# A change to a kernel

A Trainium2 kernel in Tile. Each change is traced through the code before it is run; then its result is given, and at the end why.

## The inputs

From the reference program:

~~~python
D_MODEL = 1024
BATCH = 1
SEQ = 2048
DEPTH = 1
CHUNK = 64
D_S5 = D_MODEL // 2
D_RWKV = D_MODEL - D_S5
S5_GROUP = 16
S5_GROUPS = D_S5 // S5_GROUP
S5_STATE = 64
RWKV_HEAD = 64
RWKV_HEADS = D_RWKV // RWKV_HEAD
W_RANK = 64
A_RANK = 64
G_RANK = 128
N_RW_COLS = 3 * D_RWKV + W_RANK + A_RANK + G_RANK
N_PROJ = D_S5 + N_RW_COLS
D_FF = 4 * D_MODEL
RMS_EPS = 1e-6
GN_EPS = 64e-5
DT_MIN = 1e-3
DT_MAX = 1e-1
kernel_name = "hymba_s5_rwkv7_sandwich_block"
_first_inputs = setup_inputs
_narrow_inputs = setup_inputs
~~~

The reference program's inputs, by name, type and shape:

~~~text
x: float32 [1, 2048, 1024]
g_pre_mix: float32 [1, 1024]
w_in: float32 [1, 1024, 2304]
s5_lam_re: float32 [1, 32, 64]
s5_lam_im: float32 [1, 32, 64]
s5_log_dt: float32 [1, 32]
s5_b_re: float32 [1, 32, 64, 16]
s5_b_im: float32 [1, 32, 64, 16]
s5_c_re: float32 [1, 32, 16, 64]
s5_c_im: float32 [1, 32, 16, 64]
s5_d: float32 [1, 512]
s5_w_glu: float32 [1, 512, 512]
s5_b_glu: float32 [1, 512]
rw_mu: float32 [1, 1792]
rw_w0: float32 [1, 512]
rw_w_up: float32 [1, 64, 512]
rw_a0: float32 [1, 512]
rw_a_up: float32 [1, 64, 512]
rw_g_up: float32 [1, 128, 512]
rw_k_k: float32 [1, 512]
rw_k_a: float32 [1, 512]
rw_r_k: float32 [1, 8, 64]
rw_gn_w: float32 [1, 512]
rw_gn_b: float32 [1, 512]
w_out: float32 [1, 1024, 1024]
g_post_mix: float32 [1, 1024]
g_pre_mlp: float32 [1, 1024]
w_ff_up: float32 [1, 1024, 4096]
w_ff_down: float32 [1, 4096, 1024]
g_post_mlp: float32 [1, 1024]
~~~

## The kernel

This version passes the check below. Parts that the changes do not touch are left out, as marked.

~~~python
import collections
import heapq
import math
from contextlib import ExitStack
import numpy as np
import concourse.bass as bass
import concourse.tile as tile
from concourse import mybir
F32 = mybir.dt.float32
F32R = mybir.dt.float32r
I32 = mybir.dt.int32
AF = mybir.ActivationFunctionType
ALU = mybir.AluOpType
AX = mybir.AxisListType
PSUM = bass.MemoryType.PSUM
DRAM = bass.MemoryType.DRAM
SEQ, DM, DFF = 2048, 1024, 4096
BLK = 512
NB = SEQ // BLK
HALF = 1024
C64 = 64
NH = 8
RMS_EPS, GN_EPS = 1e-6, 64e-5
E05 = math.exp(-0.5)
PCOL = {}
# ... lines 26 to 30 left out
NPAR = _o
EX_B, EX_RA, EX_RB = -6.610679816538895, 0.004348557921863183, 0.5657593955319018
EX_F, EX_G = -0.04339110492076334, 0.2880761163037704
KC = {"exb": EX_B, "exrb": EX_RB, "exg": EX_G, "one": 1.0}
KCOL = {n: i for i, n in enumerate(KC)}
KCOL["sgn"] = len(KC)
NK = len(KC) + 1
CO = {}
# ... lines 39 to 43 left out
NCON = _o
def constants():
    c = np.zeros((128, NCON), np.float32)
    p = np.arange(128)
    def put(n, v):
        o, w = CO[n]
        c[:, o:o + w] = v
    put("ident", np.eye(128))
    put("ones", 1.0)
    put("bd", (p[:, None] // 64) == (p[None] // 64))
    s = p[:, None] % 64
    t = np.arange(64)[None]
    put("mask", np.concatenate([s < t, s <= t], 1))
    d = np.zeros((8, 65))
    d[:, 0] = 1
    put("d1", d.reshape(1, 520))
    put("i0", np.eye(16).reshape(1, 256))
    kc = np.zeros((128, NK))
    for n, v in KC.items():
        kc[:, KCOL[n]] = v
    kc[:64, KCOL["sgn"]] = 1
    kc[64:, KCOL["sgn"]] = -1
    put("kc", kc)
    return c
MAGIC = 1.5 * 2.0 ** 23
LN2_HI, LN2_LO = 0.693145751953125, 1.4286068203094173e-06
PI2 = 6.28125, 0.0019350051879882812, 3.019916050561733e-07
P2H, P2L = 6.2831854820251465, -1.748455600074497e-07
class Engine:
    def __init__(self, chip, name, eng):
        self.chip, self.name, self.eng = chip, name, eng
    def __getattr__(self, op):
        def f(*args, **kw):
            outs, ins = [], []
            for i, v in enumerate(args):
                if isinstance(v, bass.AP):
                    (ins if i else outs).append(v)
            for k, v in kw.items():
                if isinstance(v, bass.AP):
                    (outs if k in ("out", "accum_out") else ins).append(v)
            if self.chip.peek is not None:
                self.chip.peek.append((self.name, outs, ins))
                return
            getattr(self.eng, op)(*args, **kw)
            self.chip.count(self.name, op, outs, ins, kw)
        return f
class Chip:
    def __init__(self, nc):
        self.nc, self.peek = nc, None
        self.free, self.ready, self.used = collections.defaultdict(float), {}, {}
        for n in ("tensor", "vector", "scalar", "gpsimd", "sync"):
            setattr(self, n, Engine(self, n, getattr(nc, n)))
        self.last, self.cols = 0.0, collections.defaultdict(float)
        self.log, self.label = [], None
    def price(self, e, op, outs, ins, kw):
        n = max(x.free_size() for x in outs[:1] + ins)
        psum = any(x.space == PSUM for x in ins)
        if e == "tensor":
            if op == "transpose":
                return 0.84 * outs[0].free_size()
            n = kw["rhs"].free_size()
            return 0.42 * n if kw["rhs"].dtype == F32R else 1.68 * max(n, kw["lhsT"].free_size())
        if e == "vector":
            if op == "reciprocal":
                return 70 + 6.25 * n
            two = psum or op not in ("tensor_scalar", "tensor_copy", "memset")
            return 66 + (1.04 if two else 0.53) * n
        if e == "scalar":
            return (50 if psum else 93) + 0.835 * n + 90 * isinstance(kw.get("bias", kw.get("scale")), bass.AP)
        if e == "gpsimd":
            return 150.0 * n if kw.get("op") == ALU.pow else 70 + 2.26 * n
        return 470
    TICK, WARM = 10240 / 3, 3060
    def warm(self, t):
        return self.cols[int(t / self.TICK) - 1] >= self.WARM
    def pe(self, t, d, op, outs, ins, kw):
        x = ins[0] if op == "transpose" else kw["rhs"]
        n = x.shape[0] / 128 * (x.free_size() if x.dtype == F32R else (2 if op == "transpose" else 4) * outs[0].free_size())
        rest = 1.0
        while True:
            k = int(t / self.TICK)
            f = d * (1 if self.cols[k - 1] >= self.WARM else 2)
            part = min(rest, max((k + 1) * self.TICK + 0.01 - t, 0.01) / f)
            self.cols[k] += n * part
            t += f * part
            rest -= part
            if rest <= 1e-9:
                return t
    DELAY = {"tensor": 250, "vector": 140, "scalar": 140, "gpsimd": 190, "sync": 150}
    def delay(self, e, w):
        if e == w:
            return 0 if e == "tensor" else 125
        return self.DELAY[e] + (90 if w == "tensor" else 0)
    def count(self, e, op, outs, ins, kw):
        t = self.free[e]
        for x in ins + outs:
            if x.name in self.ready:
                r, w = self.ready[x.name]
                if e != "sync" or w != "sync" or x in ins:
                    t = max(t, r + self.delay(e, w))
        for x in outs:
            if x.name in self.used:
                r, w = self.used[x.name]
                t = max(t, r if w == e else r + self.delay(e, w))
        d = self.price(e, op, outs, ins, kw)
        end = self.pe(t, d, op, outs, ins, kw) if e == "tensor" else t + d
        self.log.append((e, t, end, self.label, self.free[e], [x.name for x in ins]))
        self.free[e] = end
        if e == "sync":
            n = outs[0].nbytes
            end += 1700 + (n() if callable(n) else n) / 350
        for x in ins:
            if x.name not in self.used or self.used[x.name][0] < end:
                self.used[x.name] = (end, e)
        for x in outs:
            self.ready[x.name] = (max(end, self.ready.get(x.name, (0,))[0]), e)
        if e != "sync":
            self.last = max(self.last, end)
class K:
    def __init__(self, tc, a, out, dbg=None):
        self.tc, self.nc, self.a, self.out = tc, Chip(tc.nc), a, out
        self.dbg = dbg or {}
        self.ctx = ExitStack()
        self.eq, self.done, self.closed = [], {}, set()
        self.kept = [[self.w_loads(), 0.0, 5.3, None], [self.w_splits(), 0.0, 5.6, None]]
    def mark(self, label):
        self.nc.label = label
        if hasattr(self, "marks"):
            self.marks.append((label, int(self.tc.nc.cur_bb.bb.instructions[-1].name.split("-")[1])))
    def pool(self, name, bufs=1, space=None, ctx=None):
        kw = {} if space is None else {"space": space}
        return (ctx or self.ctx).enter_context(self.tc.tile_pool(name=name, bufs=bufs, **kw))
    def tt(self, *shape, ring="t"):
        pool, bufs, width, live = self.rings[ring]
        while True:
            busy = set()
            for e in self.eq:
                busy |= e[3] | e[4]
            for n in list(live):
                if n in self.closed and n not in busy:
                    live.discard(n)
            if len(live) < bufs:
                break
            yield "poll"
        x = pool.tile([128, width], F32, tag=ring, name=ring)
        live.add(x.name)
        n = 1
        for d in shape[1:]:
            n *= d
        x = x[0:shape[0], 0:n]
        if len(shape) == 3:
            x = x.rearrange("p (a b) -> p a b", b=shape[2])
        return x
    def close(self, *xs):
        for x in xs:
            self.closed.add(x.name)
    def t(self, pool, shape, tag, dt=F32, bufs=None):
        kw = {} if bufs is None else {"bufs": bufs}
        return pool.tile(list(shape), dt, tag=tag, name=tag, **kw)
    def setup(self):
        nc, a = self.nc, self.a
        self.cp = self.pool("const")
        self.wp = self.pool("w", 3)
        self.ap = self.pool("act", 8)
        self.dr = self.pool("dram", space=DRAM)
        con = self.t(self.cp, [128, NCON], "con")
        nc.sync.dma_start(out=con, in_=a["con"])
        self.con = lambda n: con[:, CO[n][0]:CO[n][0] + CO[n][1]]
        self.ident = self.con("ident")
        kc = self.con("kc")
        self.kc = lambda n: kc[:, KCOL[n]:KCOL[n] + 1]
        par = self.t(self.cp, [128, NPAR], "par")
        nc.sync.dma_start(out=par, in_=a["par"])
        self.par = lambda n, j=0: par[:, PCOL[n] + j:PCOL[n] + j + 1]
        self.parw = lambda n, w: par[:, PCOL[n]:PCOL[n] + w]
        d = self.t(self.cp, [128, 40], "der")
        self.der = {}
        o = 0
        for n, src, w, m, b in (("omu", "mu", 14, -1.0, 1.0), ("w0h", "w0", 4, 0.5, 0.0), ("a0h", "a0", 4, 0.5, 0.0),
                                ("kah", "ka", 4, 0.5, 0.0), ("ka1", "ka", 4, -0.5, 1.0), ("bgh", "bglu", 4, 0.5, 0.0)):
            nc.vector.tensor_scalar(out=d[:, o:o + w], in0=self.parw(src, w), scalar1=m, scalar2=b,
                                    op0=ALU.mult, op1=ALU.add)
            self.der[n] = d[:, o:o + w]
            o += w
        self.rstd2 = self.t(self.cp, [128, 16], "rstd2")
        self.hT = self.dbg.get("hT") or self.t(self.dr, [DM, SEQ], "hT")
        self.yT = self.dbg.get("yT") or self.t(self.dr, [512, SEQ], "yT")
        self.uT = self.t(self.dr, [512, 8, SEQ // 8], "uT")
        self.sT = self.dbg.get("sT") or self.t(self.dr, [512, 8, SEQ // 8], "sT")
        self.mixT = [self.t(self.dr, [DM, BLK], f"mixT{b}") for b in range(NB - 1)]
        self.pd = self.t(self.dr, [128, 16, 9, 32], "pd")
        self.tz = [self.t(self.dr, [2, 128, 128], f"tz{i}") for i in range(4)]
        self.s5m = self.t(self.dr, [16, 128, 4, 256], "s5m")
        self.s5c = self.t(self.dr, [16, 128, 2, 256], "s5c")
        self.s5k = self.t(self.cp, [128, 7, 32], "s5k")
        self.s5d = self.t(self.cp, [16, 32], "s5d")
        nc.sync.dma_start(out=self.s5d, in_=a["s5d"])
    def later(self, f, flag=None):
        nc = self.nc
        nc.peek = []
        f()
        ops, nc.peek = nc.peek, None
        ins, outs = ({x.name for o in ops for x in o[i]} for i in (2, 1))
        own = {x.name for x in ops[0][2]} | {x.name for x in ops[0][1]}
        self.eq.append((f, flag, ops[0][0], ins, outs, own))
    def need(self, *flags):
        for flag in flags:
            if flag not in self.done:
                yield flag
    def fire(self, *flags):
        for flag in flags:
            self.done[flag] = self.nc.last
    def bank(self, tag, shape=(128, BLK), flag=None):
        ring, pool, n = self.banks[tag]
        while len(ring) == n and ring[0] not in self.done:
            yield from self.need(ring[0])
        if len(ring) == n:
            ring.popleft()
        ring.append(flag)
        return self.t(pool, shape, tag)
    def elem(self):
        nc = self.nc
        best = None
        pi, po = set(), set()
        for i, (f, flag, e, ins, outs, own) in enumerate(self.eq):
            if i == self.look:
                break
            if not (ins & po or outs & pi or outs & po):
                t = nc.free[e]
                for x in own:
                    if x in nc.ready:
                        t = max(t, nc.ready[x][0] + nc.delay(e, nc.ready[x][1]))
                    if x in outs and x in nc.used and nc.used[x][1] != e:
                        t = max(t, nc.used[x][0] + nc.delay(e, nc.used[x][1]))
                if best is None or t < best[0]:
                    best = (t, i)
            pi |= ins
            po |= outs
        return best
    def merge(self, streams):
        nc = self.nc
        self.waits = []
        t0 = max(nc.free.values()) if self.kept else 0.0
        h = self.kept + [[g, t0, i, None] for i, g in enumerate(streams)]
        while any(x not in self.kept for x in h) or self.eq:
            r = [x for x in h if x[3] is None]
            x = min(r, key=lambda x: (x[1], x[2])) if r else None
            e = self.elem()
            if e and (x is None or e[0] <= x[1]):
                f, flag = self.eq[e[1]][:2]
                del self.eq[e[1]]
                self.mark("elem")
                nc.last = e[0]
# ... lines 297 to 301 left out
            else:
# ... lines 303 to 318 left out
                elif v == "vector":
                    x[1] = max(x[1], nc.free[v])
                elif isinstance(v, bass.AP):
                    x[1] = max(x[1], nc.ready[v.name][0])
                elif v not in self.done:
                    x[3] = v
                    x[1] = nc.last
            for y in h:
                if y[3] is not None and y[3] in self.done:
                    self.waits.append((y[0].__name__, y[3], y[1], max(y[1], self.done[y[3]] + 180)))
                    y[1] = max(y[1], self.done[y[3]] + 180)
                    y[3] = None
    def split(self, hi, lo, src, scale=None, eng=None):
        nc = self.nc
        if scale is None:
            nc.scalar.activation(out=hi, in_=src, func=AF.Copy)
            (eng or nc.vector).tensor_tensor(out=lo, in0=src, in1=hi.bitcast(F32), op=ALU.subtract)
        else:
            nc.scalar.activation(out=hi, in_=src, func=AF.Copy, scale=scale)
            nc.vector.scalar_tensor_tensor(out=lo, in0=src, scalar=scale, in1=hi.bitcast(F32),
                                           op0=ALU.mult, op1=ALU.subtract)
    def w_loads(self):
        for i, src in enumerate(self.wl):
            if i >= 3:
                yield from self.need(("ws", i - 3))
            raw = self.t(self.wp, [128, 4, 128], "raw")
            self.nc.sync.dma_start(out=raw, in_=src)
            self.wraw[i] = raw
            self.fire(("wd", i))
            yield
    def w_splits(self):
        for i in range(len(self.wl)):
            yield from self.need(("wd", i))
            if i >= 3:
                yield from self.need(("wu", i - 3))
            raw = self.wraw.pop(i)
            yield raw
            hi = self.t(self.wp, [128, 4, 128], "whi", F32R)
            lo = self.t(self.wp, [128, 4, 128], "wlo", F32R)
            v, g = self.nc.free["vector"], self.nc.free["gpsimd"]
            self.split(hi, lo, raw, eng=self.nc.vector if self.dyn and v < g + 300 else self.nc.gpsimd)
            self.whl[i] = (hi, lo)
            self.fire(("ws", i))
            yield
    def product(self, ps, act, nw, flag=None, first=None):
        nc = self.nc
        for i in range(nw):
            yield from self.need(("ws", self.wi))
            whi, wlo = self.whl.pop(self.wi)
            for k in range(4):
                if first is not None:
                    yield from self.need(first + (4 * i + k,))
                x = act[4 * i + k]
                f, l = i == 0 and k == 0, i == nw - 1 and k == 3
                nc.tensor.matmul(ps, lhsT=whi[:, k], rhs=x[0], start=f, stop=False)
                yield
# ... lines 375 to 383 left out
    def rstd(self, ss, out, n=DM, eps=RMS_EPS):
        nc = self.nc
        w = ss.shape[1]
        v = self.t(self.sm, [128, w], "rstd_v")
        nc.gpsimd.tensor_scalar(out=v, in0=ss, scalar1=1.0 / n, scalar2=eps, op0=ALU.mult, op1=ALU.add)
        nc.gpsimd.tensor_tensor(out=out, in0=v, in1=self.mhalf[:, 0:w], op=ALU.pow)
    def bcast(self, r4, flag):
        nc = self.nc
        ps = yield from self.bank("gr", flag=flag)
        for tt in range(4):
            dg = self.t(self.sm, [128, 128], "diag", bufs=2)
            nc.vector.tensor_scalar(out=dg, in0=self.ident, scalar1=r4[:, tt:tt + 1], scalar2=None, op0=ALU.mult)
            yield
            nc.tensor.matmul(ps[:, tt * 128:(tt + 1) * 128], lhsT=self.con("ones"), rhs=dg, start=True, stop=True)
        yield
        o = self.t(self.sm, [128, 512], "rbc")
        nc.scalar.copy(o, ps)
        self.fire(flag)
        return o
    def phase1(self, blocks=NB):
        nc, a = self.nc, self.a
        cx = ExitStack()
        with cx:
            self.sm = self.pool("small", 1, ctx=cx)
            self.ep = self.pool("elem", 1, ctx=cx)
            self.rings = {"t": (self.pool("tmp", 12, ctx=cx), 12, 520, set()), "s": (self.pool("s5", 7, ctx=cx), 7, 264, set())}
            self.up = self.pool("unit", 2, ctx=cx)
            self.pmm = self.pool("pmm", 2, PSUM, cx)
            self.pgr = self.pool("pgr", 2, PSUM, cx)
            self.puo = self.pool("puo", 1, PSUM, cx)
            self.ppo = self.pool("ppo", 1, PSUM, cx)
            self.pus = self.pool("pus", 2, PSUM, cx)
            p1 = self.p1 = self.pool("p1c", 1, ctx=cx)
            self.drb = self.pool("drb", 2, DRAM, cx)
            self.banks = {"mm": (collections.deque(), self.pmm, 2), "gr": (collections.deque(), self.pgr, 2)}
            self.look, self.dyn = 12, False
            self.mhalf = self.t(p1, [128, 8], "mhalf")
# ... lines 421 to 445 left out
            for x in self.ybd + [self.ebd, self.gbd, self.e16, self.g16, self.yc] + self.st:
                nc.gpsimd.memset(x, 0.0)
            two = lambda w, ms: [w[m][:, 4 * i:4 * i + 4] for m in ms for i in range(2)]
            self.wl = two(a["w_in"], order)
# ... lines 450 to 462 left out
            if "wn" in self.dbg:
                self.wl = self.wl[:2 * len(order)]
            self.wi, self.wraw, self.whl = 0, {}, {}
            self.units = [dict(b=b, j=j, s=4 * b + j) for b in range(blocks) for j in range(4)]
# ... lines 467 to 469 left out
    def chains(self):
        for u in self.units:
            yield from self.chain(u)
    def norms(self):
        for u in self.units:
            yield from self.gnorm(u)
    def inverses(self):
        for u in self.units:
            yield from self.inverse(u)
    def inputs(self):
        yield from self.first()
        for b in range(1, self.blocks):
            yield from self.need(("ta", 4 * b - 3))
            yield from self.norm(b)
            yield from self.act_split(b)
    def first(self):
        nc, a = self.nc, self.a
        xs = []
        for k in range(8):
            x = yield from self.tt(128, BLK)
            nc.sync.dma_start(out=x, in_=a["xT"][k * 128:(k + 1) * 128, 0:BLK])
            xs.append(x)
        ps = yield from self.bank("gr", (128, 4, 2), ("x0", 0))
        sq = []
        for k in range(8):
# ... lines 495 to 498 left out
            for i in range(4):
                nc.tensor.matmul(ps[:, i, :], lhsT=q[:, 128 * i:128 * i + 128], rhs=self.con("ones")[:, 0:2],
                                 start=k == 0 and i == 0, stop=k == 7, skip_group_check=True)
            self.close(q)
        r4 = self.t(self.sm, [128, 4], "rstdx")
# ... lines 504 to 511 left out
        for k in range(8):
# ... lines 513 to 515 left out
            lo = self.t(self.ap, [128, BLK], "alo", F32R)
            self.split(hi, lo, x, eng=nc.gpsimd if k % 2 else nc.vector)
            act.append((hi, lo))
            self.close(x)
            self.fire(("in", 0, k))
            yield "vector"
    def toks(self):
        for u in self.units:
            yield from self.tok_be(u)
    def preps(self):
        for u in self.units:
            yield from self.prep(u)
    def gramss(self):
        for u in self.units:
            yield from self.grams(u)
    def norm(self, b):
# ... lines 532 to 535 left out
        for q in range(10):
            if q < 8:
                xt = self.t(self.ep, [128, BLK], "xc_", bufs=2)
                r0 = t0 + (q // 2) * 128
                nc.sync.dma_start(out=xt, in_=a["x"][r0:r0 + 128, (q % 2) * 512:(q % 2) * 512 + 512])
# ... lines 541 to 552 left out
    def act_split(self, b):
# ... lines 554 to 557 left out
        def load(k):
            xs[k] = self.t(self.ep, [128, BLK], "xc_", bufs=2)
            nc.sync.dma_start(out=xs[k], in_=a["xT"][k * 128:(k + 1) * 128, t0:t0 + BLK])
        load(0)
        load(1)
        for k in range(8):
            yield from self.need(("act", b - 1, k))
            xc = xs.pop(k)
            yield xc
            nc.vector.scalar_tensor_tensor(out=xc, in0=xc, scalar=self.par("gpm", k), in1=self.rb[b],
                                           op0=ALU.mult, op1=ALU.mult)
            hi = self.t(self.ap, [128, BLK], "ahi", F32R)
            lo = self.t(self.ap, [128, BLK], "alo", F32R)
            self.split(hi, lo, xc, eng=nc.gpsimd if k % 2 else nc.vector)
            act.append((hi, lo))
            if k < 6:
                load(k + 2)
            self.fire(("in", b, k))
            yield "vector"
    def proj(self, flag, last=None, first=None):
        ps = yield from self.bank("mm", flag=flag)
        yield from self.product(ps, self.act, 2, last, first)
        return ps
    def shifted(self, ps, m, flag=None):
        nc = self.nc
# ... lines 583 to 586 left out
        def f1():
            nc.scalar.activation(out=t1, in_=ps, func=AF.Copy, scale=self.der["omu"][:, i:i + 1])
        def f2():
            nc.vector.scalar_tensor_tensor(out=o[:, 1:], in0=ps[:, :BLK - 1], scalar=mu, in1=t1[:, 1:],
                                           op0=ALU.mult, op1=ALU.add)
            nc.vector.scalar_tensor_tensor(out=o[:, 0:1], in0=self.carry[:, i:i + 1], scalar=mu, in1=t1[:, 0:1],
                                           op0=ALU.mult, op1=ALU.add)
            nc.vector.tensor_copy(self.carry[:, i:i + 1], ps[:, BLK - 1:BLK])
        self.later(f1)
        self.later(f2, flag)
        self.close(t1)
        return o
    def rank_up(self, n, p0, pn, x, j, ps):
        whi, wlo = self.lora[n]
        P = slice(p0, p0 + pn)
        for i, (w, y) in enumerate(((whi, x[0]), (wlo, x[0]), (whi, x[1]))):
            self.nc.tensor.matmul(ps, lhsT=w[P, j], rhs=y[P], start=i == 0, stop=i == 2)
    def block(self):
        nc, L = self.nc, self.later
# ... lines 606 to 620 left out
    def tok_be(self, u):
# ... lines 622 to 626 left out
        for q in range(2):
            bet.append(self.t(self.up, [128, 4, 128], "bet", bufs=4))
            ps = yield from self.bank("gr", (128, 4, 128), ("bet", u["s"], q))
            for i in range(4):
# ... lines 631 to 635 left out
    def prep(self, u):
        nc, L = self.nc, self.later
# ... lines 638 to 660 left out
        P = yield from self.tt(128, 8, 65)
        iP = yield from self.tt(128, 8, 64)
        pc = u["pc"] = self.t(up, [64, 2, 8], "pc", bufs=4)
        L(lambda: nc.scalar.activation(out=ta, in_=psa, func=AF.Tanh, scale=0.5, bias=self.der["a0h"][:, j:j + 1]), ("ta", s))
        L(lambda: nc.vector.scalar_tensor_tensor(out=w, in0=th, scalar=EX_F, in1=w, op0=ALU.mult, op1=ALU.add))
        self.close(th)
        L(lambda: (nc.gpsimd.memset(dec[:, :, 0:1], 0.0),
                   nc.scalar.activation(out=dec[:, :, 1:65], in_=ch(w), func=AF.Square, bias=self.kc("exg"))))
        self.close(w)
# ... lines 670 to 743 left out
        nc, L, up = self.nc, self.later, self.up
# ... lines 745 to 832 left out
        def fill16(q):
            for h in range(2):
                for bk in range(2):
                    o = 64 * h + 32 * bk
                    nc.scalar.copy(e16[o:o + 32, :, o + 16:o + 32],
                                   at[q][32 * bk:32 * bk + 32, h, :, 32 * bk + 16:32 * bk + 32])
        def fill32(q):
            for h in range(2):
                nc.scalar.copy(ebd[64 * h:64 * h + 32, :, 64 * h + 32:64 * h + 64], at[q][0:32, h, :, 32:64])
        def transpose():
            xc = self.t(ep, [128, 8, 32], "xc", bufs=2)
            nc.vector.transpose(out=xc.rearrange("p c t -> p (c t)"), in_=yc.rearrange("p c t -> p (c t)"))
            return xc
# ... lines 846 to 852 left out
        def first(q):
            for i in range(4):
                nc.tensor.matmul(po[:, 0, 4 * q + i, :], lhsT=e16[:, i, :], rhs=xc[:, 4 * q + i, 0:16], start=True, stop=True)
        def second(q):
            for i in range(4):
                nc.tensor.matmul(po[:, 1, 4 * q + i, :], lhsT=g16[:, i, :], rhs=yc[:, 4 * q + i, 16:32], start=True, stop=True)
        def move(q):
            for o in range(0, 128, 32):
                nc.scalar.copy(g16[o:o + 32, :, o:o + 16], po[o:o + 32, 0, 4 * q:4 * q + 4])
        def sub(q):
            y = yc[:, 4 * q:4 * q + 4, 16:32]
            nc.vector.tensor_tensor(out=y, in0=y, in1=po[:, 1, 4 * q:4 * q + 4], op=ALU.subtract)
# ... lines 865 to 990 left out
    def s5_params(self):
        nc, a, up = self.nc, self.a, self.up
        v, MUL, ADD, SUB = nc.vector, ALU.mult, ALU.add, ALU.subtract
        W = [self.t(up, [128, 2, 4, 128], "wr", bufs=4).rearrange("p h c t -> p (h c t)") for _ in range(4)]
        R = [m.rearrange("p a b -> p (a b)")[:, 512 * i:512 * i + 512] for m, _ in self.lanes for i in range(2)]
# ... lines 996 to 1002 left out
        def par(*gs):
            gs = list(gs)
            while gs:
                for g in list(gs):
                    try:
                        next(g)
                    except StopIteration:
                        gs.remove(g)
                yield
        def ts(out, x, s1, s2=None, op0=MUL, op1=ADD):
            v.tensor_scalar(out=out, in0=x, scalar1=s1, scalar2=s2, op0=op0, **({} if s2 is None else {"op1": op1}))
        def tt(out, x, y, op):
            v.tensor_tensor(out=out, in0=x, in1=y, op=op)
        def stt(out, x, s, y, op0, op1):
            v.scalar_tensor_tensor(out=out, in0=x, scalar=s, in1=y, op0=op0, op1=op1)
# ... lines 1018 to 1046 left out
        def magnitude():
            tt(x, lr, dt, MUL)
            yield
            yield from exp(mag, em1, x, 22)
# ... lines 1051 to 1126 left out
        def cmul(T, o, n, xr, xi, m):
            A, B = ([y[:, 0:32 * n].rearrange("p (g c) -> p g c", c=n) for y in m])
            b_ = lambda y: y.unsqueeze(2).to_broadcast([128, 32, n])
            (tr, ti) = T
            for out, op, y1, y2 in ((tr, SUB, xr, xi), (ti, ADD, xi, xr)):
                tt(A, tr[:, :, 0:n], b_(y1), MUL)
                tt(B, ti[:, :, 0:n], b_(y2), MUL)
                yield
                tt(out[:, :, o:o + n], A, B, op)
                yield
# ... lines 1137 to 1175 left out
        def powers():
            pf, pr = R[8], R[9]
            F, G = g16(pf), g16(pr)
# ... lines 1179 to 1183 left out
            for e in range(7):
                nc.scalar.copy(G[:, :, e::8], F[:, :, 6 - e::8])
            nc.gpsimd.memset(G[:, :, 7], 1.0)
            nc.gpsimd.memset(G[:, :, 15], 0.0)
            yield
            put(4, pf)
            put(5, pr)
        def rotations():
            tc_, tsn, E = W[1][:, 0:512], W[1][:, 512:1024], R[7]
            CT, ST, EV = g16(tc_), g16(tsn), g16(E)
            nc.gpsimd.memset(CT[:, :, 0], 1.0)
            nc.gpsimd.memset(ST[:, :, 0], 0.0)
            yield
            for i in range(4):
# ... lines 1198 to 1215 left out
            tt(k5[:, 0], m8, m8, MUL)
            nc.gpsimd.memset(EV[:, :, 8:12], 0.0)
            nc.gpsimd.memset(k5[:, 3:5], 0.0)
            yield
            put(8, E)
# ... lines 1221 to 1224 left out
    def s5_setup(self):
        nc = self.nc
        yield from self.need("s5p")
        for p in range(16):
            M = self.lanes[p % 2][0]
            wc, wd, VT, TP = (M[:, i] for i in range(4))
            prm = yield from self.tt(128, 192, ring="s")
            nc.sync.dma_start(out=prm.rearrange("p (e k) -> p e k", e=6), in_=self.pd[:, p, 0:6, :])
            B1, B1s, C1, C2, pf, pr = (prm[:, 32 * e:32 * e + 32].rearrange("p (g k) -> p g k", g=2) for e in range(6))
            yield prm
            V = yield from self.tt(128, 256, ring="s")
# ... lines 1236 to 1241 left out
            def outer(o, x1, y1, x2, y2, op):
                t = yield from self.tt(128, 256, ring="s")
                out, cb, jb = (cj, cb0, jb0) if o is V else (jc, cb1, jb1)
                nc.vector.tensor_tensor(out=out(o), in0=cb(x1), in1=jb(y1), op=ALU.mult)
                nc.gpsimd.tensor_tensor(out=out(t), in0=cb(x2), in1=jb(y2), op=ALU.mult)
                yield
                nc.gpsimd.tensor_tensor(out=o, in0=o, in1=t, op=op)
                self.close(t)
                yield
# ... lines 1251 to 1265 left out
            yield
            kp = yield from self.tt(16, 256, ring="s")
            K = kp.rearrange("p (g t c) -> p g t c", g=2, t=8)
            nc.scalar.copy(K[:, :, 1:8, :], ps[:, :, 1:8, :])
# ... lines 1270 to 1287 left out
    def s5_tables(self):
        nc = self.nc
        yield from self.need("s5p")
        for p in range(16):
            E = yield from self.tt(128, 2, 16, ring="s")
            nc.sync.dma_start(out=E, in_=self.pd[:, p, 8, :].rearrange("p (g k) -> p g k", g=2))
            t = self.lanes[p % 2][1]
            C, S = (t[:, i].rearrange("p (g w) -> p g w", g=2) for i in range(2))
# ... lines 1296 to 1298 left out
            for i in range(3):
                n = 16 << i
                q = yield from self.tt(128, 2, 128, ring="s")
                for g in range(2):
                    nc.scalar.activation(out=q[:, g, 0:n], in_=C[:, g, 0:n], func=AF.Copy, scale=E[:, g, 2 * i:2 * i + 1])
# ... lines 1304 to 1317 left out
    def s5_lane(self, lane):
# ... lines 1319 to 1345 left out
        else:
            yield from self.need(("bet", self.units[-1]["s"], 1))
            m = self.t(self.up, [128, 8, 2, 64], ("kr", "be")[lane - 2], bufs=1).rearrange("p c x t -> p (c x t)")
            m = m.rearrange("p (a b) -> p a b", a=4)
            t = self.t(self.ep, [128, BLK], "xc_", bufs=2).rearrange("p (a b) -> p a b", a=2)
        for p in range(lane, 16, 4):
            yield from self.s5_apply(1, p, m, t, "t")
    def s5_apply(self, hf, p, M, t, ring):
        nc, k5 = self.nc, self.s5k
        wc, wd, VT, TP = (M[:, i] for i in range(4))
        C, S = (t[:, i].rearrange("p (g w) -> p g w", g=2) for i in range(2))
# ... lines 1357 to 1360 left out
        U = yield from self.tt(128, 2, 128, ring=ring)
# ... lines 1362 to 1367 left out
        yield
        x = yield from self.tt(128, 2, 132, ring=ring)
        y = yield from self.tt(128, 2, 132, ring=ring)
        xi, yi = x[:, :, 1:129], y[:, :, 1:129]
        nc.scalar.copy(xi[0:64], ps[64:128])
# ... lines 1373 to 1375 left out
        yield
        nc.gpsimd.tensor_tensor(out=xi, in0=xi, in1=S, op=ALU.mult)
        yield
        nc.vector.tensor_tensor(out=yi, in0=yi, in1=xi, op=ALU.add)
# ... lines 1380 to 1385 left out
        if hf == 0:
            nc.gpsimd.tensor_copy(k5[:, 5, gs], yi[:, :, 127])
        nc.vector.tensor_tensor(out=xi, in0=yi, in1=C, op=ALU.mult)
        nc.scalar.copy(x[:, :, 0], k5[:, 3, gs])
# ... lines 1390 to 1410 left out
    def rwouts(self):
        nc = self.nc
        yield from self.need(*(("act", self.blocks - 1, k) for k in range(8)))
        A = [(self.t(self.ap, [128, BLK], "ahi", F32R), self.t(self.ap, [128, BLK], "alo", F32R)) for _ in range(4)]
        L = self.later
# ... lines 1416 to 1432 left out
    def phase2(self):
        nc = self.nc
        cx = ExitStack()
        with cx:
            self.sm = self.pool("small2", 2, ctx=cx)
            self.look, self.dyn = 40, True
            self.rings = {"t": (self.pool("tmp2", 66, ctx=cx), 66, 512, set())}
            pmm = self.pool("pmm2", 6, PSUM, cx)
            pgr = self.pool("pgr2", 2, PSUM, cx)
            self.banks = {"mm": (collections.deque(), pmm, 6), "gr": (collections.deque(), pgr, 2)}
            self.mhalf = self.t(self.sm, [128, 8], "mhalf", bufs=1)
            nc.vector.memset(self.mhalf, -0.5)
            self.yact, self.mix, self.mixs = ([[] for _ in range(NB)] for _ in range(3))
# ... lines 1446 to 1450 left out
    def hl(self):
        x = yield from self.tt(128, BLK)
        y = yield from self.tt(128, BLK)
        return x, y
    def zfirst(self):
        self.zact, self.z2 = ([[] for _ in range(NB)] for _ in range(2))
        yield from self.need(*(("act", self.blocks - 1, k) for k in range(8)))
        yield from self.need(("s5h", 0), ("s5h", 1))
        for k in range(4):
            hi, lo = (self.t(self.ap, [128, BLK], n, F32R) for n in ("ahi", "alo"))
            yield from self.zin(0, k, hi, lo)
    def s5in(self):
        for b in range(1, NB):
            if b >= 2:
                yield from self.need(("go", b - 2))
            for k in range(4):
                hi, lo = yield from self.hl()
                yield from self.zin(b, k, hi.bitcast(F32R), lo.bitcast(F32R))
    def zin(self, b, k, hi, lo):
        nc, L = self.nc, self.later
# ... lines 1471 to 1483 left out
        if b:
            self.z2[b].append(z)
        else:
            self.close(z)
        self.zact[b].append((hi, lo))
    def rwin(self):
        nc, L = self.nc, self.later
        for b in (NB - 1,):
            yield from self.need(("oo", b - 2))
            for k in range(4):
# ... lines 1494 to 1496 left out
                L(lambda y=y, hi=hi: nc.scalar.activation(out=hi.bitcast(F32R), in_=y, func=AF.Copy))
                L(lambda y=y, hi=hi, lo=lo: nc.gpsimd.tensor_tensor(out=lo.bitcast(F32R), in0=y, in1=hi, op=ALU.subtract),
                  ("rw", b, k))
                self.close(y)
                self.yact[b].append((hi, lo))
                yield
    def dense(self):
        yield from self.glu(0)
        for b in range(NB):
            if b + 1 < NB:
                yield from self.glu(b + 1)
            yield from self.wout(b)
        for hf in range(2):
            for fg in range(16):
                yield from self.ffup(hf, fg)
                if fg:
                    yield from self.ffdown(hf, fg - 1)
            yield from self.ffdown(hf, 15, ((0, 1),) if hf == 0 else ((0,), (1,)))
    def r(self, act):
        return [(x.bitcast(F32R), y.bitcast(F32R)) for x, y in act]
    def glu(self, b):
        nc, L = self.nc, self.later
        yield from self.need(("z", b, 0))
        z2 = self.z2[b]
        if b == 0:
            for hi, lo in self.zact[0]:
                z = yield from self.tt(128, BLK)
                L(lambda z=z, hi=hi, lo=lo: nc.gpsimd.tensor_tensor(out=z, in0=hi.bitcast(F32), in1=lo.bitcast(F32), op=ALU.add))
                z2.append(z)
        f = 1.0 if b else 2.0
        out = []
        for m in range(4):
# ... lines 1529 to 1544 left out
            self.close(th, z)
            out.append((hi, lo))
        if b == NB - 1:
            yield from self.need(("rw", b, 3))
        self.yact[b][0:0] = out
    def wout(self, b):
        nc, L = self.nc, self.later
        sq = yield from self.tt(128, BLK)
        ss = yield from self.tt(128, BLK)
        for m in range(8):
# ... lines 1555 to 1562 left out
            if m == 7:
                self.fire(("oo", b))
                for x in self.yact[b]:
                    self.close(*x)
            self.mix[b].append(mix)
            if b == NB - 1:
                L(lambda ps=ps, mix=mix: nc.scalar.copy(mix, ps), ("out", b, m))
            else:
                L(lambda ps=ps, mix=mix: nc.vector.tensor_tensor(out=mix, in0=mix, in1=ps, op=ALU.add), ("out", b, m))
            d = ss if m == 0 else sq
            L(lambda mix=mix, d=d: nc.scalar.activation(out=d, in_=mix, func=AF.Square), ("mix", b) if m == 0 else None)
            if m:
                L(lambda: nc.vector.tensor_tensor(out=ss, in0=ss, in1=sq, op=ALU.add), ("mix", b, 7) if m == 7 else None)
        self.close(sq)
        self.mixs[b] = ss
    def tsum(self, ss, flag, out):
        nc = self.nc
        ps = yield from self.bank("gr", (128, 4, 2), flag)
        for i in range(4):
            nc.tensor.matmul(ps[:, i, :], lhsT=ss[:, 128 * i:128 * i + 128], rhs=self.con("ones")[:, 0:2], start=True, stop=True)
        yield
        nc.vector.tensor_copy(out, ps[:, :, 0])
        self.fire(flag)
        yield
        self.rstd(out, out)
        yield
    def posts(self):
        nc, L = self.nc, self.later
        for b in range(NB):
            cols = slice(BLK * b, BLK * b + BLK)
            yield from self.need(("mix", b, 7))
            xs = []
            for m in range(8):
                x = yield from self.tt(128, BLK)
                nc.sync.dma_start(out=x, in_=self.a["xT"][128 * m:128 * m + 128, cols])
                xs.append(x)
            ss = self.mixs[b]
            yield 600.0
            r4 = self.t(self.sm, [128, 4], "r4")
            yield from self.tsum(ss, ("ms", b), r4)
            rb = yield from self.bcast(r4, ("mb", b))
            sq = yield from self.hl()
            for m in range(8):
                x, h, q = xs[m], self.mix[b][m], ss if m == 0 else sq[m % 2]
                L(lambda h=h, m=m, rb=rb: nc.vector.scalar_tensor_tensor(out=h, in0=h, scalar=self.par("gpost", m), in1=rb,
                                                                  op0=ALU.mult, op1=ALU.mult))
                L(lambda h=h, x=x: nc.vector.tensor_tensor(out=h, in0=h, in1=x, op=ALU.add))
                L(lambda h=h, m=m, cols=cols: nc.sync.dma_start(out=self.hT[128 * m:128 * m + 128, cols], in_=h))
                L(lambda h=h, q=q: nc.scalar.activation(out=q, in_=h, func=AF.Square))
                self.close(x, h)
                if m:
                    L(lambda q=q, ss=ss: nc.vector.tensor_tensor(out=ss, in0=ss, in1=q, op=ALU.add),
                      ("hsum", b) if m == 7 else None)
            yield from self.need(("hsum", b))
            yield 600.0
            yield from self.tsum(ss, ("hs", b), self.rstd2[:, 4 * b:4 * b + 4])
            self.close(ss, *sq)
            self.fire(("h", b))
    def hns(self):
        nc, L = self.nc, self.later
        for hf in range(2):
            for tb in range(2):
                b = 2 * hf + tb
                yield from self.need(("h", b))
                if hf:
                    yield from self.need(("up", 0, 15))
                rb = yield from self.bcast(self.rstd2[:, 4 * b:4 * b + 4], ("hb", b))
                for k in range(8):
                    x = yield from self.tt(128, BLK)
                    nc.sync.dma_start(out=x, in_=self.hT[128 * k:128 * k + 128, BLK * b:BLK * b + BLK])
                    if tb:
                        hi, lo = (y.bitcast(F32R) for y in (yield from self.hl()))
                    else:
                        hi, lo = (self.t(self.ap, [128, BLK], n, F32R) for n in ("ahi", "alo"))
                    L(lambda x=x, k=k, rb=rb: nc.vector.scalar_tensor_tensor(out=x, in0=x, scalar=self.par("gpmlp", k),
                                                                             in1=rb, op0=ALU.mult, op1=ALU.mult))
                    L(lambda x=x, hi=hi: nc.scalar.activation(out=hi, in_=x, func=AF.Copy))
                    L(lambda x=x, hi=hi, lo=lo: nc.vector.tensor_tensor(out=lo, in0=x, in1=hi.bitcast(F32), op=ALU.subtract),
                      ("hn", hf, tb, k))
                    self.close(x)
                    self.hact[hf][tb, k] = (hi, lo)
                    yield
    def mms(self, ps, w, x, first, last):
        nc = self.nc
        nc.tensor.matmul(ps, lhsT=w[0], rhs=x[0], start=first, stop=False)
        yield
        nc.tensor.matmul(ps, lhsT=w[0], rhs=x[1], start=False, stop=False)
        yield
        nc.tensor.matmul(ps, lhsT=w[1], rhs=x[0], start=False, stop=last)
        yield
    def weights(self):
        yield from self.need(("ws", self.wi))
        return self.whl.pop(self.wi)
    def wdone(self):
        self.fire(("wu", self.wi))
        self.wi += 1
    def ffup(self, hf, fg):
        nc, L = self.nc, self.later
        A = self.fa = getattr(self, "fa", {})
        for m in range(2):
            ps = []
            for tb in range(2):
                x = yield from self.bank("mm", flag=("up", hf, fg, m, tb))
                ps.append(x)
            for i in range(2):
                w = yield from self.weights()
                for tb in range(2):
                    for k in range(4):
                        kk = 4 * i + k
                        if fg == 0 and m == 0:
                            yield from self.need(("hn", hf, tb, kk))
                        yield from self.mms(ps[tb], (w[0][:, k], w[1][:, k]), self.hact[hf][tb, kk], kk == 0, kk == 7)
                self.wdone()
            for tb in range(2):
# ... lines 1677 to 1679 left out
                L(lambda r=r, p=ps[tb]: nc.scalar.activation(out=r, in_=p, func=AF.Relu), ("up", hf, fg, m, tb))
                L(lambda r=r, s=s: nc.gpsimd.tensor_tensor(out=s, in0=r, in1=r, op=ALU.mult))
                L(lambda r=r, hi=hi: nc.scalar.activation(out=hi.bitcast(F32R), in_=r, func=AF.Square))
                L(lambda s=s, hi=hi, lo=lo: nc.vector.tensor_tensor(out=lo.bitcast(F32R), in0=s, in1=hi, op=ALU.subtract),
# ... lines 1684 to 1692 left out
        nc, L = self.nc, self.later
# ... lines 1694 to 1705 left out
        nc, L = self.nc, self.later
# ... lines 1707 to 1730 left out
    def finals(self):
        nc, L = self.nc, self.later
        for hf in range(2):
            for tb in range(2):
                b = 2 * hf + tb
                cols = slice(BLK * b, BLK * b + BLK)
                yield from self.need(("up", hf, 15))
                xs = []
                for m in range(8):
                    x = yield from self.tt(128, BLK)
                    nc.sync.dma_start(out=x, in_=self.hT[128 * m:128 * m + 128, cols])
                    xs.append(x)
                yield from self.need(("fs", hf, tb))
                ss = self.fs[hf, tb]
                last = hf and tb
                if not last:
                    yield 600.0
# ... lines 1748 to 1751 left out
                for m in range(8):
                    x, y = xs[m], self.acc[hf][m, tb]
                    L(lambda y=y, m=m, rb=rb: nc.vector.scalar_tensor_tensor(out=y, in0=y, scalar=self.par("gpostm", m), in1=rb,
                                                                             op0=ALU.mult, op1=ALU.mult))
                    e = nc.gpsimd if m % 2 else nc.vector
                    L(lambda y=y, x=x, e=e: e.tensor_tensor(out=y, in0=y, in1=x, op=ALU.add))
                    L(lambda y=y, m=m, cols=cols: nc.sync.dma_start(out=self.out[128 * m:128 * m + 128, cols], in_=y))
                    self.close(x, y)
def layer(tc, args, out):
    k = K(tc, args, out)
    with k.ctx:
        k.setup()
        with tc.manual_schedule():
            k.phase1()
            k.phase2()
def host_inputs(I):
    I = {k: np.asarray(v) for k, v in I.items()}
# ... lines 1769 to 1773 left out
    def tiles(w, nk):
        n = w.shape[1] // 128
        return c(w.reshape(nk, 128, n, 128).transpose(2, 1, 0, 3))
    o["w_in"] = tiles(I["w_in"][0], 8)
    o["w_glu"] = tiles(I["s5_w_glu"][0], 4)
# ... lines 1779 to 1783 left out
    o["g_up"] = c(I["rw_g_up"][0])
    cols = lambda v: v.reshape(-1, 128).T
    names = {"gpm": "g_pre_mix", "mu": "rw_mu", "w0": "rw_w0", "a0": "rw_a0", "kk": "rw_k_k", "ka": "rw_k_a",
             "rk": "rw_r_k", "gnw": "rw_gn_w", "gnb": "rw_gn_b", "bglu": "s5_b_glu", "gpost": "g_post_mix",
             "gpmlp": "g_pre_mlp", "gpostm": "g_post_mlp"}
    o["par"] = c(np.concatenate([cols(I[names[n]][0].reshape(-1)) for n in PCOL], 1))
    two = lambda x, y: np.concatenate([x, y], 0)
    lam = [I["s5_lam_re"][0].T, I["s5_lam_im"][0].T, np.broadcast_to(I["s5_log_dt"][0], (64, 32))]
# ... lines 1792 to 1797 left out
    o["con"] = constants()
    return o
def kernel(**inputs):
    import concourse.bacc as _bacc
    import concourse.tile as _tile
    from concourse import mybir as _mybir
    from concourse.bass_utils import run_bass_kernel_spmd as _run
    nc = _bacc.Bacc("TRN2", target_bir_lowering=False, num_devices=1)
    arrays, args = {}, {}
    for name, a in host_inputs(inputs).items():
        arrays[f"in_{name}_dram"] = a
        args[name] = nc.dram_tensor(f"in_{name}_dram", a.shape, _mybir.dt.from_np(a.dtype), kind="ExternalInput").ap()
    out = nc.dram_tensor("out_0_dram", (DM, SEQ), F32, kind="ExternalOutput").ap()
    with _tile.TileContext(nc) as tc:
        layer(tc, args, out)
    r = _run(nc, [arrays], core_ids=[0])
    return np.ascontiguousarray(r.results[0]["out_0_dram"].T)[None]
~~~

## The check

Each version is built for the chip and then run in the instruction-level simulator with its race detector on. The run must end, and the outputs must be finite and agree with the reference within bounds. A version can fail by a data race, a semaphore race, a deadlock, NaN or inf, wrong values, a read of memory that it has not written, or a refusal by the build. The simulator fills memory that was never written with NaN and refuses most reads of bytes that still belong to an earlier tile. Tile gives a tile its slot at its first write; tiles of one tag take their slots in the order in which the code first writes them, while other ready work may be reordered; a deadlock over slots is found when the kernel is built. The race detector takes semaphore waits and drains, with what follows from them, as order. Queue order serves between TensorE's matmuls and transposes, except in the row-tile case below; on another engine it does not order a compute instruction's write after an earlier compute instruction's read, whatever the distance. It also counts as data races, when nothing orders them, two engines on one PSUM bank and 32-partition quadrant, reads included; two matmuls from different row tiles of one tiling mode into one bank and quadrant; and two Pool instructions in which different Q7 cores both read or both write the same 16 partitions, the cores being counted from each operand's start partition. A wait on an engine's compute instruction covers its earlier compute instructions. Most reads of SBUF or PSUM bytes last written under another tensor's name are refused, padding included.

## Change 1, to the kernel above

~~~diff
--- before.py
+++ after.py
@@ -93,6 +93,7 @@
         self.free, self.ready, self.used = collections.defaultdict(float), {}, {}
         for n in ("tensor", "vector", "scalar", "gpsimd", "sync"):
             setattr(self, n, Engine(self, n, getattr(nc, n)))
+        self.old, self.dma = {}, 0.0
         self.last, self.cols = 0.0, collections.defaultdict(float)
         self.log, self.label = [], None
     def price(self, e, op, outs, ins, kw):
@@ -129,11 +130,11 @@
             rest -= part
             if rest <= 1e-9:
                 return t
-    DELAY = {"tensor": 250, "vector": 140, "scalar": 140, "gpsimd": 190, "sync": 150}
+    DELAY = {"tensor": 250, "vector": 140, "scalar": 130, "gpsimd": 165, "sync": 150}
     def delay(self, e, w):
         if e == w:
             return 0 if e == "tensor" else 125
-        return self.DELAY[e] + (90 if w == "tensor" else 0)
+        return self.DELAY[e] + (60 if w == "tensor" else -60 if w == "gpsimd" and e != "sync" else 0)
     def count(self, e, op, outs, ins, kw):
         t = self.free[e]
         for x in ins + outs:
@@ -142,8 +143,8 @@
                 if e != "sync" or w != "sync" or x in ins:
                     t = max(t, r + self.delay(e, w))
         for x in outs:
-            if x.name in self.used:
-                r, w = self.used[x.name]
+            old = self.old.pop(x.name, None)
+            for r, w in (self.used.get(x.name, (0, e)), self.used.get(old, (0, e)), self.ready.get(old, (0, e))):
                 t = max(t, r if w == e else r + self.delay(e, w))
         d = self.price(e, op, outs, ins, kw)
         end = self.pe(t, d, op, outs, ins, kw) if e == "tensor" else t + d
@@ -151,7 +152,8 @@
         self.free[e] = end
         if e == "sync":
             n = outs[0].nbytes
-            end += 1700 + (n() if callable(n) else n) / 350
+            self.dma = max(self.dma, t + 1150) + (n() if callable(n) else n) / 357
+            end = self.dma + 780
         for x in ins:
             if x.name not in self.used or self.used[x.name][0] < end:
                 self.used[x.name] = (end, e)
@@ -164,7 +166,7 @@
         self.tc, self.nc, self.a, self.out = tc, Chip(tc.nc), a, out
         self.dbg = dbg or {}
         self.ctx = ExitStack()
-        self.eq, self.done, self.closed = [], {}, set()
+        self.eq, self.done, self.closed, self.slots = [], {}, set(), {}
         self.kept = [[self.w_loads(), 0.0, 5.3, None], [self.w_splits(), 0.0, 5.6, None]]
     def mark(self, label):
         self.nc.label = label
@@ -186,6 +188,7 @@
                 break
             yield "poll"
         x = pool.tile([128, width], F32, tag=ring, name=ring)
+        self.reuse(x, pool, ring, bufs)
         live.add(x.name)
         n = 1
         for d in shape[1:]:
@@ -199,7 +202,14 @@
             self.closed.add(x.name)
     def t(self, pool, shape, tag, dt=F32, bufs=None):
         kw = {} if bufs is None else {"bufs": bufs}
-        return pool.tile(list(shape), dt, tag=tag, name=tag, **kw)
+        x = pool.tile(list(shape), dt, tag=tag, name=tag, **kw)
+        self.reuse(x, pool, tag, bufs or pool.bufs)
+        return x
+    def reuse(self, x, pool, tag, n):
+        q = self.slots.setdefault((id(pool), tag), collections.deque())
+        if len(q) == n:
+            self.nc.old[x.name] = q.popleft()
+        q.append(x.name)
     def setup(self):
         nc, a = self.nc, self.a
         self.cp = self.pool("const")
@@ -1607,7 +1617,8 @@
                 L(lambda h=h, m=m, rb=rb: nc.vector.scalar_tensor_tensor(out=h, in0=h, scalar=self.par("gpost", m), in1=rb,
                                                                   op0=ALU.mult, op1=ALU.mult))
                 L(lambda h=h, x=x: nc.vector.tensor_tensor(out=h, in0=h, in1=x, op=ALU.add))
-                L(lambda h=h, m=m, cols=cols: nc.sync.dma_start(out=self.hT[128 * m:128 * m + 128, cols], in_=h))
+                L(lambda h=h, m=m, cols=cols: nc.sync.dma_start(out=self.hT[128 * m:128 * m + 128, cols], in_=h),
+                  ("hw", b, m))
                 L(lambda h=h, q=q: nc.scalar.activation(out=q, in_=h, func=AF.Square))
                 self.close(x, h)
                 if m:
@@ -1628,6 +1639,7 @@
                     yield from self.need(("up", 0, 15))
                 rb = yield from self.bcast(self.rstd2[:, 4 * b:4 * b + 4], ("hb", b))
                 for k in range(8):
+                    yield from self.need(("hw", b, k))
                     x = yield from self.tt(128, BLK)
                     nc.sync.dma_start(out=x, in_=self.hT[128 * k:128 * k + 128, BLK * b:BLK * b + BLK])
                     if tb:
~~~

### Trace

1. The diff, hunk by hunk.
- `Chip.__init__`: adds the Python fields `self.old` and `self.dma`; no tile, bank or semaphore.
- `DELAY` and `delay`: new latency numbers in the Python timing model.
- `count`, loop over `outs`: the modelled start also takes the times of the tile named in `self.old`.
- `count`, sync branch: DMA end times now come from one running clock, `self.dma`.
- `K.__init__`: adds the dict `self.slots`.
- `tt`: calls `self.reuse(x, pool, ring, bufs)` for rings "t" and "s".
- `t` and new `reuse`: one deque per pool and tag; reads `pool.bufs`.
- `posts`: the store of `h` into `self.hT` gains the flag `("hw", b, m)`.
- `hns`: waits for `("hw", b, k)` before loading `self.hT` rows `128 * k`.

2. What the model controls. `Engine.f` issues `getattr(self.eng, op)(*args, **kw)` and then calls `self.chip.count`. The times feed `merge` and `elem`, which choose the next stream or deferred entry. No operand, shape or engine is edited, apart from the choice in `w_splits`: `nc.vector if self.dyn and v < g + 300 else self.nc.gpsimd`. That subtract reads SBUF tiles `raw` and `hi` and writes SBUF tile `lo`, so GpSimd meets no PSUM operand. Tile derives its semaphores from the order of the trace. The change is therefore a new trace order plus one new constraint on it.

3. `delay` by hand. Vector after tensor: 140 + 60 = 200. Scalar after gpsimd: 130 - 60 = 70. Sync after gpsimd: 150 + 0 = 150. Tensor after gpsimd: 250 - 60 = 190. Every value is positive, and all five engine names remain keys.

4. `count`, new loop. For an output without history the three pairs are `(0, e)`, so `w == e` and `t = max(t, 0)`. With `old` equal to `None`, `self.used.get(None, (0, e))` returns the default. Can the loop lower `t` or raise an error? It only takes maxima over two-element tuples, which is the form both dicts store. Under `later`, `peek` returns before `count`, so `self.old.pop` runs only at real issue.

5. The DMA clock. A `[128, 512]` fp32 load is 262144 bytes, 734 at the divisor 357. Issued at 0: `self.dma` = 1150 + 734 = 1884, end 2664, against 470 + 1700 + 749 = 2919 before. Second load, issued at 470: max(1884, 1620) + 734 = 2618, end 3398, against 3389 before. The eighth ends at 1884 + 7 × 734 + 780 = 7802, against 3760 + 2449 = 6209. Bursts now look slower, so readers of loaded tiles are traced later. `self.free[e] = end` stands above the branch and keeps the 470 issue cost.

6. `reuse`. For tag "raw" in pool "w" with 3 buffers: tiles 0, 1, 2 fill the deque, tile 3 records tile 0, tile 4 records tile 1, the last tile n records n - 3. The record reaches only `self.nc.old`, a timing input; Tile still assigns the real slot. A repeated `id(pool)` after the phase 1 pools close would give a stale name and a wrong time, never an address. `pool.bufs` is evaluated whenever `bufs` is `None`, first at `con` in `setup`. `pool` passes `bufs=bufs` to `tile_pool` for every pool; whether the object exposes it under that name is not printed, and no finding is drawn from it.

7. The read of `hT`. Can `hns` trace its load before `posts` traces the store? The load is issued directly, while the store is deferred through `L`. In the old code `hns` waited for `("h", b)`, which follows `("hsum", b)`, the flag on the last `ss` add. That add depends on the Squares into `q`, and each Square only reads `h`, as the store does. The test in `elem`, `ins & po or outs & pi or outs & po`, does not hold one reader behind another, so a Square may pass its store. The chain to `("h", b)` thus never forced the stores, and a new timing could expose that. The added `yield from self.need(("hw", b, k))` closes it: for b = 0, k = 0 the load of rows 0 to 127, columns 0 to 511 follows the store with m = 0; for b = 3, k = 7 rows 896 to 1023, columns 1536 to 2047 follow the store with m = 7. The Trainium skill, page "DMA: Bandwidth & Descriptors", states that a shared queue does not order two DMAs and that a completion wait is needed. With the store traced first on tile `hT`, Tile sees the read after write and emits that wait.

8. Does the new flag fire? `later` stores it in the entry, and `merge` unpacks `f, flag = self.eq[e[1]][:2]`. The firing lines of `merge` are left out. `posts` queues 8 flagged stores for each b in 0 to 3, 32 flags, and `hns` needs exactly b = 2·hf + tb, k in 0 to 7. All 8 entries of block b are in `self.eq` before `("hsum", b)` is awaited. Can such an entry starve? The front entry meets empty `pi` and `po`, so `elem` always offers a candidate, and an entry needs no ring slot to issue. `hns` waits before `self.tt`, so the wait takes no new slot. No cycle passes through the flag.

9. The other reader, `finals`. It loads `hT` after `("up", hf, 15)`. In `ffup` the first group (`fg == 0 and m == 0`) needs `("hn", hf, tb, kk)` for both tb and kk 0 to 7, and each of those now follows `("hw", b, k)`. `dense` runs fg 0 to 15 in sequence. The line firing `("up", hf, 15)` is left out; placed after group 0, it puts every store of that half first.

10. Slots under a new order. `tt` polls until `len(live) < bufs`, counting a tile free only when closed and absent from every queued entry. `bank` waits for `ring[0]` to be done. The weight tags wait on `("ws", i - 3)` and `("wu", i - 3)` against 3 buffers. These guards test flags and names, not times, so they hold for any numbers from steps 3 and 5. The tag "rbc" has 2 buffers in phase 2, shared by `posts`, `hns` and probably `finals`; its readers are deferred. `hns` for hf = 1 waits on `("up", 0, 15)`, after all its own hf = 0 readers, yet the interleaving of `posts` block b + 1 with `hns` block b depends partly on timing. The bodies of chain, gnorm, grams, prep, norm, ffdown and the s5 streams are left out, and their guards cannot be traced. Space is unchanged.

11. Weighing. No printed line gives a certain fault. The possible ones, in order of meeting: a missing `pool.bufs` at build, a slot deadlock from a shifted order on an unguarded tag, and a read traced before its write in an omitted stream. The riskiest access is the load of `self.hT` in `hns`, closed by `yield from self.need(("hw", b, k))`. The version should pass.

Verdict before the run: it passes the check (chance of passing: 80 in 100).

### Result

The version passed the check.

## Why change 1 passed

A near version produced NaN or inf:

~~~text
NonfiniteError: hT_78 has 65536 nan elements, 100%
~~~

From that version to this one:

~~~diff
--- before.py
+++ after.py
@@ -1618,5 +1618,6 @@
                                                                   op0=ALU.mult, op1=ALU.mult))
                 L(lambda h=h, x=x: nc.vector.tensor_tensor(out=h, in0=h, in1=x, op=ALU.add))
-                L(lambda h=h, m=m, cols=cols: nc.sync.dma_start(out=self.hT[128 * m:128 * m + 128, cols], in_=h))
+                L(lambda h=h, m=m, cols=cols: nc.sync.dma_start(out=self.hT[128 * m:128 * m + 128, cols], in_=h),
+                  ("hw", b, m))
                 L(lambda h=h, q=q: nc.scalar.activation(out=q, in_=h, func=AF.Square))
                 self.close(x, h)
@@ -1639,4 +1640,5 @@
                 rb = yield from self.bcast(self.rstd2[:, 4 * b:4 * b + 4], ("hb", b))
                 for k in range(8):
+                    yield from self.need(("hw", b, k))
                     x = yield from self.tt(128, BLK)
                     nc.sync.dma_start(out=x, in_=self.hT[128 * k:128 * k + 128, BLK * b:BLK * b + BLK])
~~~

The place most exposed to the new timing numbers is the round trip through `self.hT`. `posts` defers its store through `L`, while `hns` issues its load at once. The rule comes from the code: among the first `self.look` entries, `elem` holds an entry back only on `ins & po or outs & pi or outs & po`, so the Square, which only reads `h`, may pass the store, which also only reads `h`. `("h", b)` follows the Squares through `("hsum", b)`, not the stores. Tile takes its dependencies from trace order, so a load traced first gets no wait on the store.

The near version lacks the flag `("hw", b, m)` and `yield from self.need(("hw", b, k))`. Its message counts 65536 NaN elements in `hT_78`: 128 × 512, one whole block read before it was written. The reader is likely the load in `hns`; the message does not name it. The starting kernel has the same unguarded lines, and there, likely, only the old timing numbers put each store first. With the flag the store is traced before the load and Tile emits the completion wait that the Trainium skill, page "DMA: Bandwidth & Descriptors", requires between dependent DMAs. On a chip the unguarded load would return stale HBM bytes (not run).

The trace in hindsight. The forecast was right. Step 7 decided it: the Square may pass the store in `elem`, and `need(("hw", b, k))` closes the gap. Step 6 left `pool.bufs` open; the build accepted it. Step 8 rested on the left-out firing lines of `merge`; the run ended, so the 32 flags fire. Step 9 rested on the left-out line that fires `("up", hf, 15)`, and step 10 on omitted streams and a guess that `finals` shares "rbc". The pass settles those doubts for this trace order in the simulator only, not for other timing numbers.

To carry over. When a change alters the timing model that picks the trace order in a hand-written scheduler, check every directly issued load of a DRAM scratch tile whose store is deferred. The flag that the load waits on must follow the store itself, not a sibling instruction that reads the same source tile.
